# A change to a kernel

A Trainium2 kernel in Tile for eight cores. Each change is traced through the code before it is run; then its result is given, and at the end why.

## The inputs

From the reference program:

~~~python
D_MODEL = 1024
BATCH = 1
SEQ = 2048
DEPTH = 1
CHUNK = 64
Q_BLOCK = 128
MIX_WIDTH = D_MODEL
DIFF_WIDTH = MIX_WIDTH // 2
HGRN_WIDTH = MIX_WIDTH - DIFF_WIDTH
DIFF_HEAD_DIM = 64
DIFF_HEADS = DIFF_WIDTH // (2 * DIFF_HEAD_DIM)
HGRN_EXPAND = 128
HGRN_HEADS = HGRN_WIDTH // HGRN_EXPAND
HGRN_DK = HGRN_EXPAND
HGRN_DV = HGRN_WIDTH // HGRN_HEADS
D_FF = ((8 * D_MODEL + 3 * 256 - 1) // (3 * 256)) * 256
NORM_EPS = 1e-6
IN_WIDTHS = (
    2 * DIFF_HEADS * DIFF_HEAD_DIM,
    2 * DIFF_HEADS * DIFF_HEAD_DIM,
    DIFF_HEADS * 2 * DIFF_HEAD_DIM,
    HGRN_HEADS * HGRN_DK,
    HGRN_HEADS * HGRN_DK,
    HGRN_HEADS * HGRN_DV,
    HGRN_HEADS * HGRN_DV,
)
D_IN = sum(IN_WIDTHS)
SPLIT_POINTS = tuple(int(v) for v in np.cumsum(IN_WIDTHS)[:-1])
kernel_name = "hymba_diffattn_hgrn2_trunk"
_drawn_inputs = setup_float32
def setup_float32(seed: int = 0) -> dict:
    key = jax.random.key(0)
    ks = jax.random.split(key, 17)
    def normal(k, shape, scale):
        return jax.random.normal(k, shape, jnp.float32) * scale
    return {
        "x": normal(ks[0], (BATCH, SEQ, D_MODEL), 1.0),
        "attn_norm_g": 1.0 + normal(ks[1], (DEPTH, D_MODEL), 0.02),
        "w_in": normal(ks[2], (DEPTH, D_MODEL, D_IN), D_MODEL ** -0.5),
        "q_norm_g": 1.0 + normal(ks[3], (DEPTH, DIFF_HEAD_DIM), 0.02),
        "k_norm_g": 1.0 + normal(ks[4], (DEPTH, DIFF_HEAD_DIM), 0.02),
        "lambda_q1": normal(ks[5], (DEPTH, DIFF_HEAD_DIM), 0.1),
        "lambda_k1": normal(ks[6], (DEPTH, DIFF_HEAD_DIM), 0.1),
        "lambda_q2": normal(ks[7], (DEPTH, DIFF_HEAD_DIM), 0.1),
        "lambda_k2": normal(ks[8], (DEPTH, DIFF_HEAD_DIM), 0.1),
        "subln_g": 1.0 + normal(ks[9], (DEPTH, 2 * DIFF_HEAD_DIM), 0.02),
        "lower_bounds": normal(ks[10], (DEPTH, HGRN_HEADS * HGRN_DK), 0.1),
        "hgrn_norm_g": 1.0 + normal(ks[11], (DEPTH, HGRN_DV), 0.02),
        "w_out": normal(ks[12], (DEPTH, MIX_WIDTH, D_MODEL), MIX_WIDTH ** -0.5),
        "ffn_norm_g": 1.0 + normal(ks[13], (DEPTH, D_MODEL), 0.02),
        "w_gate": normal(ks[14], (DEPTH, D_MODEL, D_FF), D_MODEL ** -0.5),
        "w_up": normal(ks[15], (DEPTH, D_MODEL, D_FF), D_MODEL ** -0.5),
        "w_down": normal(ks[16], (DEPTH, D_FF, D_MODEL), D_FF ** -0.5),
    }
def setup_float32(seed=0):
    import zlib
    import numpy as np
    out = dict(_drawn_inputs(seed))
    spreads = {}
    factors = {'q_norm_g': 4.432,
     'k_norm_g': 5.52,
     'lambda_q1': 8.0,
     'lambda_k2': 2.952,
     'subln_g': 4.934,
     'hgrn_norm_g': 6.869,
     'ffn_norm_g': 4.325}
    for name, (base, spread) in spreads.items():
        noise = np.random.default_rng([zlib.crc32(name.encode()), seed]).standard_normal(out[name].shape)
        drawn = base * np.exp(spread * noise) if base else spread * noise
        out[name] = __import__('jax').numpy.asarray(drawn.astype(out[name].dtype))
    for name, factor in factors.items():
        out[name] = (out[name] * factor).astype(out[name].dtype)
    return out
def setup_inputs():
    return {k: jnp.asarray(v).astype(jnp.bfloat16) for k, v in setup_float32(0).items()}
~~~

## The kernel

This version passes the check below. Parts that the changes do not touch are left out, as marked.

~~~python
import math
import numpy as np
import ml_dtypes
from concourse import mybir
import concourse.bass as bass
AF = mybir.ActivationFunctionType
ALU = mybir.AluOpType
AX = mybir.AxisListType
BF = mybir.dt.bfloat16
F16 = mybir.dt.float16
F32 = mybir.dt.float32
U16 = mybir.dt.uint16
EPS = 1e-6
BIG = 30000.0
GROUPS = [list(range(8))]
READY = (7.9, 8.8, 16.0)
def input_shard_spec():
    return {"x": (None, ("core_a", "core_b", "hbm"), None)}
def _tables():
    s = np.arange(128)[:, None]
    t = np.arange(128)[None, :]
    def level(m):
        return (s // (2 * m) == t // (2 * m)) & (s % (2 * m) < m) & (t % (2 * m) >= m)
# ... lines 24 to 50 left out
class _Op:
    def __init__(self, eng, cost, fn, deps, prio, alloc, free):
        self.eng, self.cost, self.fn, self.deps, self.prio = eng, cost, fn, deps, prio
        self.alloc, self.free, self.start, self.end, self.on = alloc, free, None, None, None
        self.root, self.bank = self, None
class _Plan:
    LAT = {"PE": 0.2, "ACT": 0.13, "DVE": 0.13, "POOL": 0.15, "EXT": 0.0}
    def __init__(self, limits, banks):
        self.ops, self.limits, self.idle = [], limits, list(banks)
    def op(self, eng, cost, fn, deps=(), prio=0.0, alloc=None, free=None):
        if isinstance(eng, str):
            eng, cost = (eng,), (cost,)
        o = _Op(eng, cost, fn, [d for d in deps if d is not None], prio, alloc, free)
        self.ops.append(o)
        return o
    def run(self, avail):
# ... lines 67 to 71 left out
        while todo:
            for r in sorted([r for r in releases if r[0] <= t], key=lambda r: r[0]):
                releases.remove(r)
                used[r[1].alloc] -= 1
                self.idle.append(r[1].bank)
            horizon = []
            progressed = False
            for o in todo:
# ... lines 80 to 84 left out
                for e, c in zip(o.eng, o.cost):
# ... lines 86 to 89 left out
                    else:
                        horizon.append(at)
                if best is None:
                    continue
# ... lines 94 to 97 left out
                if o.alloc:
                    used[o.alloc] += 1
                    o.bank = self.idle.pop(0)
                for f in o.free or ():
                    releases.append((o.end + 0.1, f))
                todo.remove(o)
                done.append(o)
                progressed = True
                break
# ... lines 107 to 113 left out
def kernel(tc, ins, outs):
    nc = tc.nc
    out = outs[0]
    T = {k: nc.inline_tensor(v, name="tab_" + k) for k, v in _tables().items()}
    W_WO, W_WG, W_R1, W_T, W_R3, W_M = 0, 16384, 61440, 106496, 118784, 163840
    A_X, A_HT = W_M, W_M + 4096
    A_KA, A_QA, A_VA = W_M + 8192, W_M + 16384, W_M + 20480
    A_Z = W_M + 24640 + 32
    A_Z = (A_Z + 31) // 32 * 32
    A_MIX = A_HT
    with (
        tc.tile_pool(name="const", bufs=1) as cp,
        tc.tile_pool(name="small", bufs=4) as sp,
        tc.tile_pool(name="map", bufs=1) as mp,
        tc.tile_pool(name="ps", bufs=1, space=bass.MemoryType.PSUM) as pp,
    ):
        def psum(i, shape, dt=F32):
            return pp.tile(shape, dt, name=f"bank{i}", offset=i * 2048)
        def dep(inst, on):
            tc.add_manual_dep(inst.ins, on.ins.name, mybir.DependencyInfo(mybir.DependencyClass.Sync, mybir.DependencyReason.DATA),
                              reason="queue order")
        def behind(inst, on):
            tc.add_manual_dep(inst.ins, on.ins.name, mybir.DependencyInfo(mybir.DependencyClass.NoSync, mybir.DependencyReason.DATA),
                              reason="issue order")
        def at(shape, dt, off, name):
            return mp.tile(shape, dt, name=name, offset=off)
        chain = []
        def wload(dst, src, after=None):
            d = nc.sync.dma_start(out=dst, in_=src)
            if len(chain) >= 3:
                dep(d, chain[-3])
            if after is not None:
                dep(d, after)
            chain.append(d)
        onesb = cp.tile([128, 128], BF, name="onesb")
        nc.vector.memset(onesb[:], 1.0)
        zb = cp.tile([128, 512], BF, name="zb")
# ... lines 151 to 154 left out
        xt = at([128, 2, 1024], BF, A_X, "xt")
        xd = ins["x"][0].rearrange("(t p) d -> p t d", p=128)
        nc.sync.dma_start(out=xt[:, 0], in_=xd[:, 0])
        nc.sync.dma_start(out=xt[:, 1], in_=xd[:, 1])
        nc.scalar.preload_act_table_set("natural_log_exp_and_others")
        def cload(name, shape, dt, src, eng=None):
            t = cp.tile(shape, dt, name=name)
            (eng or nc.gpsimd).dma_start(out=t[:], in_=src)
            return t
        idh = cload("idh", [128, 128], F16, T["idh"][:], nc.scalar)
        ag = cload("ag", [128, 8], BF, ins["attn_norm_g"][0].rearrange("(k p) -> p k", p=128), nc.scalar)
        wid = ins["w_in"][0].rearrange("(k p) e -> p k e", p=128)
        NQ, NK, NV, NQR, NF, NI, NG = range(7)
        slot = {}
        place = {NK: 5, NQ: 6, NV: 0, NF: 1, NQR: 2, NG: 3, NI: 4}
        order = [NK, NQ, NV, NQR, NG, NF, NI]
        def win_load(n, after=None):
            for hf in range(2):
                wload(slot[n][:, hf * 4:hf * 4 + 4], wid[:, hf * 4:hf * 4 + 4, n * 512:(n + 1) * 512], after=after if hf == 0 else None)
        for n in order:
            slot[n] = at([128, 8, 512], BF, W_R1 + place[n] * 8192, f"win{n}")
            if n in (NK, NQ, NV, NQR):
                win_load(n)
        KA = at([128, 2, 2048], F16, A_KA, "KA")
        QA = at([128, 2, 1024], F16, A_QA, "QA")
        pk = cload("pk", [128, 1024], U16, T["pk"][:], nc.scalar)
        blk, idb, nidh, m0 = (pk[:, i * 128:(i + 1) * 128].bitcast(d) for i, d in enumerate([BF, BF, F16, BF]))
        mk = pk[:, 512:1024].rearrange("p (l n) -> p l n", l=4)
        qg = cp.tile([128, 1], BF, name="qg")
        kg = cp.tile([128, 1], BF, name="kg")
        for g, n in ((kg, "k_norm_g"), (qg, "q_norm_g")):
            for j in range(2):
                nc.gpsimd.dma_start(out=g[j * 64:j * 64 + 64, :], in_=ins[n][0].rearrange("(p o) -> p o", o=1))
        lamv = cp.tile([128, 4, 64], BF, name="lamv")
        for i, n in enumerate(["lambda_q1", "lambda_q2", "lambda_k1", "lambda_k2"]):
            nc.gpsimd.dma_start(out=lamv[:, i], in_=ins[n][0:1, :].to_broadcast([128, 64]))
        sg = cload("sg", [128, 1], BF, ins["subln_g"][0].rearrange("(p o) -> p o", o=1))
        hg = cload("hg", [128, 1], BF, ins["hgrn_norm_g"][0].rearrange("(p o) -> p o", o=1))
        fg = cload("fg", [128, 8], BF, ins["ffn_norm_g"][0].rearrange("(k p) -> p k", p=128))
        pid = nc.gpsimd.partition_id()
        wt = cp.tile([128, 72], F32, name="wt")
        nc.gpsimd.dma_start(out=wt[:], in_=T["wt"][bass.ds(pid, 1), :].to_broadcast([128, 72]))
        VA = at([128, 16, 130], BF, A_VA, "VA")
        eps64 = cp.tile([128, 1], F32, name="eps64")
        nc.vector.memset(eps64[:], 64 * EPS)
        eps = cp.tile([128, 1], F32, name="eps")
        nc.vector.memset(eps[:], EPS)
        scm = cp.tile([128, 4, 256], BF, name="scm")
        nc.gpsimd.memset(scm[:], 1.0)
        nc.gpsimd.memset(scm[:, :, 0:1], 0.0)
        agf = cp.tile([128, 8], F32, name="agf")
        nc.scalar.copy(agf[:], ag[:])
        hT = at([128, 8, 256], F16, A_HT, "hT")
        for t in range(2):
            junk = at([128, 1024], BF, W_R3 + t * 2048, f"junk{t}")
            xn = at([128, 1024], F16, W_R3 + 4096 + t * 2048, f"xn{t}")
            ss = sp.tile([128, 1], F32, name="ss")
            nc.scalar.activation(junk[:], xt[:, t], AF.Square, accum_out=ss[:])
            ln = sp.tile([128, 1], F32, name="ln")
            nc.scalar.activation(ln[:], ss[:], AF.Ln, scale=1.0 / 1024, bias=eps[:])
            rs = sp.tile([128, 1], F32, name="rs")
            nc.scalar.activation(rs[:], ln[:], AF.Exp, scale=-0.5)
            nc.vector.tensor_scalar(xn[:], xt[:, t], rs[:], None, op0=ALU.mult)
            pt = psum(1 + t, [128, 8, 128], F16)
            for k in range(8):
# ... lines 220 to 225 left out
        kgf = cp.tile([128, 1], F32, name="kgf")
        qgf = cp.tile([128, 1], F32, name="qgf")
        with tc.issue_after(hev.ins):
# ... lines 229 to 231 left out
            nc.vector.memset(KA[64:128], 0.0)
        nc.gpsimd.dma_start(out=KA[64:81], in_=T["ka"][bass.ds(pid, 1)].rearrange("o r j n -> (o r) j n"))
        nc.gpsimd.dma_start(out=QA[64:81], in_=T["qa"][:])
        ET = mybir.EngineType
        order_guard = tc.manual_schedule(engines={ET.PE, ET.Activation, ET.DVE, ET.Pool})
        order_guard.__enter__()
        R = W_R3
        mixT = at([128, 8, 256], BF, A_MIX, "mixT")
        bc = at([128, 4, 256], F32, R, "bc")
        kh = at([128, 4, 256], BF, R + 20480, "kh")
        qh = at([128, 4, 256], BF, R + 22528, "qh")
        gT = at([128, 4, 256], BF, R + 24576, "gT")
        vh = at([128, 2, 512], BF, R + 26624, "vh")
        fa = at([128, 4, 256], F32, R + 28672, "fa")
        fb = at([128, 4, 256], F32, R + 32768, "fb")
        def fl(t):
            return t[:].rearrange("p a b -> p (a b)")
        sc0 = at([128, 4, 256], BF, R + 14336, "sc0")
        sc1 = at([128, 4, 128], BF, R + 16384, "sc1")
        odT = at([128, 8, 128], BF, W_T + 8192, "odT")
        plan = _Plan(dict(s1=3, s2=3, po=2, pj=4, hg=2, mm=2, wo=4), [0, 3, 4, 5, 6, 7, 1, 2])
        X = plan.op
        B = {}
        now = [None]
        def bank(key, shape, dt=F32):
            B[key] = psum(now[0].bank, shape, dt)
            return B[key]
        corder = [7, 0, 6, 1, 5, 2, 4, 3]
        LEAD = 14
        def qcol(c):
            return slice(c * 128, (c + 1) * 128)
        ksrc = at([128, 8, 256], F16, A_Z, "ksrc")
        qsrc = at([128, 8, 128], F16, A_Z + 4096, "qsrc")
        vsrc = at([128, 8, 2, 130], BF, A_Z + 6144, "vsrc")
        nlam = cp.tile([128, 1], F32, name="nlam")
        sgf = cp.tile([128, 1], F32, name="sgf")
        hgf = cp.tile([128, 1], F32, name="hgf")
        lam_init = 0.8 - 0.6 * math.exp(-0.3 * 0)
        h_in = [X("EXT", READY[t], lambda e: None) for t in range(2)]
        c_in = X("EXT", READY[2], lambda e: None)
        ones_ = X("POOL", 0.06, lambda e: nc.gpsimd.memset(vsrc[:, :, :, 128:130], 1.0), [], -20000)
        def kproj(half, t):
            def fn(e):
                ps = bank((NK, half), [128, 2, 256]) if t == 0 else B[NK, half]
                tk = slice(t * 128, (t + 1) * 128)
                for m in range(2):
                    c = (half * 2 + m) * 128
                    for k in range(8):
                        nc.tensor.matmul(ps[:, m, tk], slot[NK][:, k, c:c + 128], hT[:, k, tk], start=(k == 0), stop=(k == 7))
            return fn
        def qk_norm(n, half, src, prio):
            o = W_R3 + 8192 + half * 6144
            key = (n, half)
            def sqf(e):
                B["nsq", n, half] = at([128, 2, 256], BF, o, f"sq{n}{half}")
                nc.scalar.activation(B["nsq", n, half][:], B[key][:], AF.Square)
            def p2f(e):
                p2 = bank(("np2", n, half), [128, 512])
                nc.tensor.matmul(p2[:], blk, B["nsq", n, half][:].rearrange("p a b -> p (a b)"), start=True, stop=True)
            def lnf(e):
                rt = B["nrt", n, half] = at([128, 2, 256], F32, o + 2048, f"rt{n}{half}")
                sc_, bi = (1.0 / 64, eps) if n == NK else (1.0, eps64)
                nc.scalar.activation(rt[:].rearrange("p a b -> p (a b)"), B["np2", n, half][:], AF.Ln, scale=sc_, bias=bi[:])
            def exf(e):
                nc.scalar.activation(B["nrt", n, half][:], B["nrt", n, half][:], AF.Exp, scale=-0.5)
            def outf(e):
                hs = slice(half * 2, half * 2 + 2)
                if n == NK:
                    dst, g = ksrc[:].rearrange("p (h r) n -> p h r n", r=2)[:, hs, 0], kgf
                else:
                    dst, g = qsrc[:].rearrange("p (h r) n -> p h (r n)", r=2)[:, hs], qgf
                nc.vector.scalar_tensor_tensor(dst, B[key][:], g[:], B["nrt", n, half][:], op0=ALU.mult, op1=ALU.mult)
            a_ = X("ACT", 0.48, sqf, [src], prio)
            b_ = X("PE", 0.27, p2f, [a_], prio, alloc="mm")
            c_ = X("ACT", 0.57, lnf, [b_], prio, free=[b_])
            d_ = X("ACT", 0.52, exf, [c_], prio)
            e_ = X("DVE", 0.67, outf, [d_], prio, free=[src.root])
            nrm.append(d_)
            if n == NQ:
                return e_
            kv = ksrc[:].rearrange("p (h r) n -> p h r n", r=2)
            hs = slice(half * 2, half * 2 + 2)
            return X("DVE", 0.2, lambda e: nc.vector.tensor_copy(kv[:, hs, 1], kv[:, hs, 0]), [e_], prio)
        nrm = []
        k0_ = [X("PE", 1.05, kproj(h_, 0), [h_in[0]], -30000 + h_, alloc="pj") for h_ in range(2)]
        k1_ = [X("PE", 1.05, kproj(h_, 1), [h_in[1], k0_[h_]], -29900 + h_) for h_ in range(2)]
        for h_ in range(2):
            k1_[h_].root = k0_[h_]
        kd = [qk_norm(NK, h_, k1_[h_], -32000 + h_) for h_ in range(2)]
        xg = {}
        def ksend(e):
            xg["cm"] = tc.collective(replica_groups=GROUPS, shared_outs=[KA[0:64], QA[0:64], VA[:]], sems=3)
            xg["cc"] = cc = xg["cm"].__enter__()
            xg["k"] = sum(cc.remote_dma_broadcast_einops(KA[0:64, j].rearrange("p (r n) -> p r n", r=8), ksrc[j * 64:j * 64 + 64],
                                                         remote_sem=cc.sems[0], rearrange="R p S n -> S p R n") for j in range(2))
            win_load(NG, cc.last_trigger)
        def qsend(e):
            cc = xg["cc"]
            xg["q"] = sum(cc.remote_dma_broadcast_einops(QA[0:64, j].rearrange("p (r n) -> p r n", r=8), qsrc[j * 64:j * 64 + 64],
                                                         remote_sem=cc.sems[1], rearrange="R p S n -> S p R n") for j in range(2))
            win_load(NF, cc.last_trigger)
        def vsendf(e):
            cc = xg["cc"]
            xg["v"] = cc.remote_dma_broadcast_einops(VA[:].rearrange("p (r j) n -> p r (j n)", r=8), vsrc[:].rearrange("p s j n -> p s (j n)"),
                                                     remote_sem=cc.sems[2], rearrange="R p S n -> S p R n")
            win_load(NI, cc.last_trigger)
            wod = ins["w_out"][0].rearrange("(k p) e -> p k e", p=128)
            for k in range(0, 8, 2):
                wload(wo[:, k:k + 2], wod[:, k:k + 2], after=None)
        def waitx(e):
            cc = xg["cc"]
            cc.wait_inc(cc.sems[0], xg["k"], acquire=[KA[0:64]])
            cc.wait_inc(cc.sems[1], xg["q"], acquire=[QA[0:64]])
        def waitv(e):
            cc = xg["cc"]
            cc.wait_inc(cc.sems[2], xg["v"], acquire=[VA[:]])
            xg["cm"].__exit__(None, None, None)
        ks_ = X("POOL", 0.1, ksend, kd, -32000)
        def proj_t(n, half, prio):
            key = (n, half)
            prev = None
            for q in range(4):
                def fn(e, q=q):
                    ps = bank(key, [128, 2, 256]) if q == 0 else B[key]
                    m = q // 2
                    c = (half * 2 + m) * 128
                    for k in range(q % 2 * 4, q % 2 * 4 + 4):
                        nc.tensor.matmul(ps[:, m], slot[n][:, k, c:c + 128], hT[:, k], start=(k == 0), stop=(k == 7))
                last, prev = prev, X("PE", 0.525, fn, [prev], prio, alloc="pj" if q == 0 else None)
                prev.root = last.root if last else prev
            return prev
        qd = [qk_norm(NQ, h_, proj_t(NQ, h_, -28000 + h_), -31000 + h_) for h_ in range(2)]
        qs_ = X("POOL", 0.1, qsend, qd + [ks_], -31000)
        def lamf(e):
            lp = sp.tile([128, 2, 64], F32, name="lp", bufs=1)
            nc.vector.tensor_mul(lp[:], lamv[:, 0:2], lamv[:, 2:4])
            xg["ls"] = sp.tile([128, 2], F32, name="ls")
            nc.vector.reduce_sum(xg["ls"][:], lp[:], axis=AX.X)
            nc.vector.tensor_scalar(sgf[:], sg[:], 1.0 - lam_init, None, op0=ALU.mult)
            nc.vector.tensor_copy(hgf[:], hg[:])
        def lef(e):
            xg["le"] = sp.tile([128, 2], F32, name="le")
            nc.scalar.activation(xg["le"][:], xg["ls"][:], AF.Exp)
        l1_ = X("DVE", 0.55, lamf, [c_in], -25000)
        l2_ = X("ACT", 0.1, lef, [l1_], -25000)
        l3_ = X("DVE", 0.07, lambda e: nc.vector.scalar_tensor_tensor(
            nlam[:], xg["le"][:, 1:2], -lam_init, xg["le"][:, 0:1], op0=ALU.add, op1=ALU.subtract), [l2_], -25000)
        def proj_n(n, t, prio):
            pv_ = None
            for q in range(4):
                def fn(e, q=q):
                    ps = bank((n, t), [128, 512]) if q == 0 else B[n, t]
                    for k in range(q * 2, q * 2 + 2):
                        nc.tensor.matmul(ps[:], hT[:, k, t * 128:(t + 1) * 128], slot[n][:, k], start=(k == 0), stop=(k == 7))
                last, pv_ = pv_, X("PE", 0.526, fn, [pv_], prio, alloc="pj" if q == 0 else None)
                pv_.root = last.root if last else pv_
            return pv_
        vv = vsrc[:].rearrange("p (h r) j n -> p h r j n", r=2)
        vd = []
        for t in range(2):
            p = proj_n(NV, t, -27000 + t)
            a_ = X(("DVE", "ACT"), (0.6, 0.5), lambda e, t=t: (e.copy if e is nc.scalar else e.tensor_copy)(
                vv[:, :, 0, t, 0:128], B[NV, t][:].rearrange("p (h n) -> p h n", h=4)), [p], -30000, free=[p.root])
            vd.append(X("DVE", 0.2, lambda e, t=t: nc.vector.tensor_copy(vv[:, :, 1, t, 0:128], vv[:, :, 0, t, 0:128]), [a_], -30000))
        vs_ = X("POOL", 0.1, vsendf, vd + [qs_, ones_], -30000)
        qa_fly = X("EXT", 4.0, lambda e: None, [qs_])
        va_fly = X("EXT", 4.0, lambda e: None, [vs_])
        qa_in = X("POOL", 0.1, waitx, [qa_fly, vs_], -20000)
        va_in = X("POOL", 0.1, waitv, [va_fly, qa_in], -20000)
        ka_in = qa_in
        prev = l2_
        qh_, g_ = [], []
        for n, dst, lst in ((NQR, qh, qh_), (NG, gT, g_)):
            for half in range(2):
                p = proj_t(n, half, -9000 + half if n == NQR else -8900 + half)
                prev = X("ACT", 0.48 + (1.3 if not qh_ else 0), lambda e, n=n, dst=dst, half=half: nc.scalar.activation(
                    dst[:, half * 2:half * 2 + 2], B[n, half][:], AF.Silu), [p, prev] + nrm, -9000, free=[p.root])
                lst.append(prev)
        tbl = X("ACT", 1.3, lambda e: nc.scalar.preload_act_table_set("natural_log_exp_and_others"), [prev], -9000)
        fbs, bcs, fas = [], [], []
        for half in range(2):
            hs = slice(half * 2, half * 2 + 2)
            p = proj_t(NF, half, -3000 + half)
            c_ = X("DVE", 0.6, lambda e, half=half, hs=hs: nc.vector.tensor_scalar_max(fa[:, hs], B[NF, half][:], -16.0), [p], -9000, free=[p.root])
            e_ = X("ACT", 0.48, lambda e, hs=hs: nc.scalar.activation(fb[:, hs], fa[:, hs], AF.Exp, scale=-1.0), [c_, tbl], -9000)
            l_ = X("ACT", 0.48, lambda e, hs=hs: nc.scalar.activation(fb[:, hs], fb[:, hs], AF.Ln, bias=1.0), [e_], -9000)
            bcs.append(X("DVE", 1.1, lambda e, hs=hs: nc.vector.tensor_tensor_scan(
                bc[:, hs].rearrange("p a b -> p (a b)"), scm[:, hs].rearrange("p a b -> p (a b)"),
                fb[:, hs].rearrange("p a b -> p (a b)"), 0.0, op0=ALU.mult, op1=ALU.add), [l_], -9000))
            fas.append(X("POOL", 1.22, lambda e, hs=hs: nc.gpsimd.tensor_add(fa[:, hs], fa[:, hs], fb[:, hs]), [l_], -9000))
        zs = X("POOL", 0.9, lambda e: [nc.gpsimd.memset(z, 0.0) for z in (sc0[:, :, 0:128], sc1[:])], kd + qd, -8000)
        def dlf(e):
            B["Dl"] = at([128, 4, 256], F32, R + 32768, "Dl")
            e.tensor_sub(B["Dl"][:], bc[:], bc[:, :, 255:256].to_broadcast([128, 4, 256]))
        El = at([128, 4, 256], BF, A_Z, "El")
        kl = at([128, 4, 256], BF, W_T + 10240, "kl")
        kt = at([128, 2, 4, 128], BF, W_T + 5120, "kt")
        dl_ = X(("DVE", "POOL"), (1.14, 2.3), dlf, bcs + fas, -8500)
        kh_ = X("ACT", 0.95, lambda e: nc.scalar.activation(kh[:], fa[:], AF.Exp, scale=-1.0), fas, -8500)
        el_ = X("ACT", 0.95, lambda e: nc.scalar.activation(El[:], B["Dl"][:], AF.Exp), [dl_], -8500)
        vh_ = []
        for t in range(2):
            pv_ = proj_n(NI, t, -2500 + t)
            vh_.append(X(("ACT", "DVE"), (0.48, 0.6), lambda e, t=t: (e.copy if e is nc.scalar else e.tensor_copy)(vh[:, t], B[NI, t][:]), [pv_], -4000, free=[pv_.root]))
        s2n = [(c, k0, j) for c in corder for k0 in range(0, 2 * c + 2, 4) for j in range(2)]
        at_unit = {}
        for n, u in enumerate(s2n):
            at_unit.setdefault(u[0], n)
        qa_ok = {}
        n1 = 0
        mh_hist = []
        for c in corder:
            n = 256 * (c + 1)
            parts = (n + 511) // 512
            pr1 = 10.0 * (n1 - LEAD) if n1 >= 0 else 0
            mpl, mh = [], []
            red = []
            for pi in range(parts):
                for j in range(2):
                    k0 = pi * 512
                    kn = min(512, n - k0)
                    def mmf(e, c=c, j=j, k0=k0, kn=kn):
                        S = bank(("s1", c, j, k0), [128, 512])
                        nc.tensor.matmul(S[:, 0:kn], QA[:, j, qcol(c)], KA[:, j, k0:k0 + kn], start=True, stop=True)
                    def rdf(e, c=c, j=j, k0=k0, kn=kn, pi=pi, mp=mpl):
                        if not mp:
                            mp.append(sp.tile([128, 2, 4], F32, name="mpt"))
                        nc.vector.reduce_max(mp[0][:, j, pi:pi + 1], B["s1", c, j, k0][:, 0:kn], axis=AX.X)
                    pr_ = 10.0 * (n1 - LEAD) if n1 >= LEAD else -3500 + n1
                    n1 += 1
                    m_ = X("PE", 0.263 * kn / 512, mmf, [ka_in, qa_in], pr_, alloc="s1")
                    red.append(X("DVE", 0.065 + 0.533 * kn / 512, rdf, [m_], pr_, free=[m_]))
            def mhf(e, mp=mpl, mh=mh, parts=parts):
                mh.append(sp.tile([128, 2], F16, name="mh"))
                nc.vector.reduce_max(mh[0][:], mp[0][:, :, 0:parts], axis=AX.X)
            def pmf(e, c=c, mh=mh):
                pm = bank(("pm", c), [128, 2, 128])
                for jj in range(2):
                    nc.tensor.matmul(pm[64:65, jj], mh[0][:, jj:jj + 1], nidh, start=True, stop=True)
            pr_ -= 50
            if pr_ < 0:
                pr_ -= 3500
            a_ = X("DVE", 0.08, mhf, red, pr_)
            b_ = X("PE", 0.14, pmf, [a_], pr_, alloc="mm")
            qa_ok[c] = X("ACT", 0.265, lambda e, c=c: nc.scalar.copy(QA[64:65, :, qcol(c)], B["pm", c][64:65]), [b_], pr_, free=[b_])
        pvs = []
        od_ = []
        for n, (c, k0, j) in enumerate(s2n):
            nk = 2 * (c + 1)
            kn = min(4, nk - k0)
            def exf(e, c=c, k0=k0, j=j, kn=kn, n=n):
                B["P", n] = at([128, 4, 128], BF, W_T + (n % 5) * 1024, f"P{c}{j}{k0}")
                nc.scalar.activation(B["P", n][:, 0:kn], B["s2", c, k0, j][:, 0:kn], AF.Exp)
            def s2f(e, c=c, k0=k0, j=j, kn=kn):
                S = bank(("s2", c, k0, j), [128, 4, 128])
                for k in range(kn):
                    nc.tensor.matmul(S[:, k], KA[:, j, (k0 + k) * 128:(k0 + k + 1) * 128], QA[:, j, qcol(c)], start=True, stop=True)
            def pvf(e, c=c, k0=k0, j=j, kn=kn, n=n, nk=nk):
                if (k0, j) == (0, 0):
                    bank(("po", c), [128, 2, 256])
                po = B["po", c]
                for k in range(kn):
                    kb = k0 + k
                    nc.tensor.matmul(po[:, j, 0:130], B["P", n][:, k], VA[:, kb], start=(kb == 0 and j == 0), stop=(kb == nk - 1 and j == 1))
            pr_ = 10.0 * n
            m_ = X("PE", 0.066 * kn, s2f, [qa_ok[c]], pr_, alloc="s2")
            e_ = X("ACT", 0.05 + 0.107 * kn, exf,
                   [m_, tbl] + ([pvs[n - 5]] if n >= 5 else []), pr_, free=[m_])
            last = pvs[-1:]
            pvs.append(X("PE", 0.068 * kn, pvf, [e_, va_in] + pvs[-1:], pr_ - 25, alloc="po" if (k0, j) == (0, 0) else None))
            if (k0, j) != (0, 0):
                pvs[-1].root = last[0].root
            if k0 + kn == nk and j == 1:
                t_ = {}
                def f0(e, c=c, t_=t_):
                    t_["r"] = sp.tile([128, 2], F32, name="r")
                    nc.vector.reciprocal(t_["r"][:], B["po", c][:, :, 128])
                def f1(e, c=c, t_=t_):
                    t_["c1"] = sp.tile([128, 1], F32, name="c1")
                    nc.vector.tensor_mul(t_["c1"][:], t_["r"][:, 1:2], nlam[:])
                def f2(e, c=c, t_=t_):
                    t_["o0"] = sp.tile([128, 128], F32, name="o0", bufs=2)
                    if e is nc.scalar:
                        nc.scalar.mul(t_["o0"][:], B["po", c][:, 0, 0:128], t_["r"][:, 0:1])
                    else:
                        nc.vector.tensor_scalar(t_["o0"][:], B["po", c][:, 0, 0:128], t_["r"][:, 0:1], None, op0=ALU.mult)
                def f3(e, c=c, t_=t_):
                    t_["od"] = sp.tile([128, 128], F32, name="od", bufs=2)
                    nc.vector.scalar_tensor_tensor(t_["od"][:], B["po", c][:, 1, 0:128], t_["c1"][:], t_["o0"][:], op0=ALU.mult, op1=ALU.add)
                def f4(e, t_=t_):
                    t_["ss"] = sp.tile([128, 1], F32, name="ss2")
                    jk = sp.tile([128, 128], BF, name="jk", bufs=2)
                    nc.scalar.activation(jk[:], t_["od"][:], AF.Square, accum_out=t_["ss"][:])
                def f5(e, t_=t_):
                    t_["ln"] = sp.tile([128, 1], F32, name="ln2")
                    nc.scalar.activation(t_["ln"][:], t_["ss"][:], AF.Ln, scale=1.0 / 128, bias=eps[:])
                def f6(e, t_=t_):
                    t_["rs"] = sp.tile([128, 1], F32, name="rs2")
                    nc.scalar.activation(t_["rs"][:], t_["ln"][:], AF.Exp, scale=-0.5)
                def f7(e, t_=t_):
                    t_["on"] = sp.tile([128, 128], BF, name="on", bufs=3)
                    e.tensor_scalar(t_["on"][:], t_["od"][:], t_["rs"][:], None, op0=ALU.mult)
                def f8(e, c=c, t_=t_):
                    pt = bank(("pt", c), [128, 128], BF)
                    nc.tensor.transpose(pt[:], t_["on"][:], idb)
                def f9(e, c=c):
                    if e is nc.scalar:
                        nc.scalar.mul(odT[:, c], B["pt", c][:], sgf[:])
                    else:
                        nc.vector.tensor_scalar(odT[:, c], B["pt", c][:], sgf[:], None, op0=ALU.mult)
                q = pr_ - 60
                x0 = X("DVE", 0.08, f0, [pvs[-1]], q)
                x1_ = X("DVE", 0.07, f1, [x0], q)
                x2 = X(("ACT", "DVE"), (0.25, 0.26), f2, [x0], q)
                x3 = X("DVE", 0.263, f3, [x1_, x2], q, free=[pvs[-1].root])
                x4 = X("ACT", 0.3, f4, [x3], q)
                x5 = X("ACT", 0.19, f5, [x4], q)
                x6 = X("ACT", 0.1, f6, [x5], q)
                x7 = X("DVE", 0.2, f7, [x6], q)
                x8 = X("PE", 0.07, f8, [x7], q, alloc="mm")
                od_.append(X(("DVE", "ACT"), (0.19, 0.25), f9, [x8], q, free=[x8]))
        KL = [at([128, 1024], BF, R + 4096 + i * 4096, f"KL{i}") for i in range(2)]
        QL = [at([128, 1024], BF, R + 6144 + i * 4096, f"QL{i}") for i in range(2)]
# ... lines 555 to 558 left out
        LV = [4, 128, 8, 64, 32, 16]
        lev = {}
        def lv_geom(i):
            m = LV[i]
            nb = 1024 // (2 * m) if m > 4 else 128
            return m, nb, 1024 // nb, fl(bc).rearrange("p (n w) -> p n w", n=nb)
        def lv_exp(i):
            m, nb, w, b3 = lv_geom(i)
            E = at([128, nb, w], BF, R + 36864 + (i % 2) * 4096, f"E{i}")
            nc.scalar.activation(E[:], lev[i][0][:], AF.Exp)
            lev[i].append(E)
            if m == 4:
                E2 = at([128, nb, w], BF, R + 36864 + 2048 + (i % 2) * 4096, f"F{i}")
                nc.scalar.activation(E2[:], lev[i][0][:], AF.Exp, scale=-1.0)
                lev[i].append(E2)
        hp_ = [0.0]
        def hx(eng, cost, fn, deps=(), alloc=None, free=None, step=7.0, lift=0.0):
            hp_[0] += step
            return X(eng, cost, fn, deps, hp_[0] - lift, alloc, free)
        def diff_on(i):
            m, nb, w, b3 = lv_geom(i)
            def fn(e):
                D = at([128, nb, w], F32, R + 28672 + (i % 2) * 4096, f"D{i}")
                if m > 4:
                    lo, up = slice(0, m), slice(m, 2 * m)
                    rf = b3[:, :, m - 1:m].to_broadcast([128, nb, m])
                    e.tensor_sub(D[:, :, lo], b3[:, :, lo], rf)
                    e.tensor_sub(D[:, :, up], rf, b3[:, :, up])
                else:
                    e.tensor_sub(D[:], b3, b3[:, :, 3:4].to_broadcast([128, nb, w]))
                lev[i] = [D]
            return fn
        def mul_half(i, q):
            m, nb, w, b3 = lv_geom(i)
            def fn(e):
                buf, src = ((KL, kh), (QL, qh))[q]
                dst, a3 = (x.rearrange("p (n w) -> p n w", n=nb) for x in (buf[i % 2][:], fl(src)))
                sl = slice(0, 8) if m == 4 else (slice(0, m), slice(m, 2 * m))[q]
                e.tensor_mul(dst[:, :, sl], a3[:, :, sl], lev[i][-1 if q else 1][:, :, sl])
            return fn
        ex, mu, mmx, df, evs = {}, {}, {}, {}, [zs]
        def lv_head(i):
            m = LV[i]
            df[i] = hx(("POOL", "DVE"), (1.9, 1.14), diff_on(i), bcs + [kh_, el_] + ([ex[i - 2]] if i >= 2 else []), step=2)
            ex[i] = hx("ACT", 1.9 if m == 4 else 0.95, lambda e, i=i: lv_exp(i), [df[i], tbl] + ([*mu[i - 2]] if i >= 2 else []), step=2)
            mu[i] = [hx(("DVE", "POOL"), (0.6, 2.1) if m == 4 else (0.34, 1.1), mul_half(i, q), [ex[i], kh_] + qh_ + (mmx[i - 2] if i >= 2 else []), step=2)
                     for q in range(2)]
        def lv_tail(i):
            m = LV[i]
            mmx[i] = []
            for t in range(1 if m == 128 else 2):
                def fm(e, t=t):
# ... lines 611 to 613 left out
                    if m <= 8 or m == 128:
                        qs = slice(128, 256) if m == 128 else slice(o, o + 128)
                        for h in range(4):
                            nc.tensor.matmul(ps[:, h], K4[:, h, o:o + 128], Q4[:, h, qs], start=True, stop=True)
# ... lines 618 to 622 left out
                def fe(e, t=t):
                    ps = B["hg", i, t]
                    cp_ = e.copy if e is nc.scalar else e.tensor_copy
                    if m == 128:
                        cp_(sc0[:, :, 128:256], ps[:])
                    elif m <= 8:
                        nc.vector.copy_predicated(sct[t], mk[:, 3 if m == 4 else 2].unsqueeze(1).to_broadcast([128, 4, 128]), ps[:])
                    else:
                        for b0 in range(0, 128, 2 * m):
                            cp_(sct[t][b0:b0 + m, :, b0 + m:b0 + 2 * m], ps[b0:b0 + m, :, 0:m])
                a_ = hx("PE", 0.27, fm, mu[i], alloc="hg", step=2)
                mmx[i].append(a_)
                if m <= 8:
                    eng, cost = "DVE", 0.61
                elif m == 128:
                    eng, cost = ("ACT", "DVE"), (0.48, 0.6)
                else:
                    k_ = 64 // m
                    eng, cost = ("ACT", "DVE"), (k_ * (0.06 + 0.003 * m), k_ * (0.12 + 0.003 * m))
                evs.append(hx(eng, cost, fe, [a_, zs] + evs[-1:], free=[a_], step=2))
        lv_head(0)
        kl_ = hx(("DVE", "POOL"), (0.6, 2.2), lambda e: e.tensor_mul(kl[:], kh[:], El[:]), [kh_, el_])
        lv_tail(0)
        lv_head(1)
        def trf(e):
            pt = bank("klT", [128, 2, 4, 128], BF)
            for t in range(2):
                for h in range(4):
                    nc.tensor.transpose(pt[:, t, h], kl[:, h, t * 128:(t + 1) * 128], idb)
        tr_ = hx("PE", 0.53, trf, [kl_], alloc="hg")
        kt_ = hx(("DVE", "ACT"), (0.6, 0.95), lambda e: (e.copy if e is nc.scalar else e.tensor_copy)(kt[:], B["klT"][:]), [tr_], free=[tr_])
        lv_tail(1)
        def uf(e):
            pu = bank("pu", [128, 4, 128])
            for h in range(4):
                for t in range(2):
                    nc.tensor.matmul(pu[:, h], kt[:, t, h], vh[:, t, h * 128:(h + 1) * 128], start=(t == 0), stop=(t == 1))
        u_ = hx("PE", 0.53, uf, [kt_] + vh_, alloc="hg")
        us = at([128, 520], U16, A_Z + 8352, "us")
        us0 = hx(("ACT", "DVE"), (0.48, 0.6), lambda e: (e.copy if e is nc.scalar else e.tensor_copy)(
            us[:, 0:512].bitcast(BF), B["pu"][:].rearrange("p a b -> p (a b)")), [u_], free=[u_], lift=60)
        us1 = hx(("DVE", "POOL"), (0.07, 0.1), lambda e: e.tensor_copy(us[:, 512:520].bitcast(F32), bc[:, :, 255]), bcs)
        ug = {}
        def sendf(e):
            UG = ug["t"] = at([128, 8, 520], U16, A_Z, "UG")
            ug["cm"] = tc.collective(replica_groups=GROUPS, shared_outs=[UG[:]], sems=1)
            ug["cc"] = cc = ug["cm"].__enter__()
            ug["inc"] = cc.remote_dma_broadcast_einops(UG[:], us[:], remote_sem=cc.sems[0], repeat="R p f -> S p R f")
        def waitf(e):
            ug["cc"].wait_inc(ug["cc"].sems[0], ug["inc"], acquire=[ug["t"][:]])
            ug["cm"].__exit__(None, None, None)
        snd = hx("POOL", 0.1, sendf, [us0, us1], lift=60)
        fly = X("EXT", 7.0, lambda e: None, [snd])
        ugw = hx("POOL", 0.05, waitf, [fly])
        lv_head(2)
        lv_tail(2)
        lv_head(3)
        pr = sp.tile([128, 4, 8, 8], F32, name="pr", bufs=1)
        sm = sp.tile([128, 4, 8], F32, name="sm", bufs=1)
        wj = sp.tile([128, 4, 8], F32, name="wj", bufs=1)
        def prf(e):
            Bv = ug["t"][:, :, 512:520].bitcast(F32).rearrange("p i h -> p h i")
            for h in range(4):
                e.tensor_mul(pr[:, h], Bv[:, h].unsqueeze(1).to_broadcast([128, 8, 8]),
                             wt[:, 0:64].rearrange("p (j i) -> p j i", j=8))
        pr_x = hx(("POOL", "DVE"), (1.25, 0.6), prf, [ugw])
        def smf(e):
            nc.vector.reduce_sum(sm[:], pr[:], axis=AX.X)
            nc.vector.tensor_add(sm[:], sm[:], wt[:, 64:72].unsqueeze(1).to_broadcast([128, 4, 8]))
# ... lines 692 to 698 left out
        def uwf(e, j):
            if "uw" not in ug:
                ug["uw"] = at([128, 7, 4, 128], BF, R + 28672, "uw")
            e.tensor_mul(ug["uw"][:, j], ug["t"][:, j, 0:512].bitcast(BF).rearrange("p (h n) -> p h n", h=4),
                         wj[:, :, j:j + 1].to_broadcast([128, 4, 128]))
# ... lines 704 to 707 left out
        qb_ = hx(("POOL", "DVE"), (2.2, 0.6), lambda e: e.tensor_mul(qb[:], qh[:], Eb[:]), [eb_] + qh_, step=2)
        def sinf(e):
            ps = bank("psS", [128, 512])
            for j in range(7):
                nc.tensor.matmul(ps[:], idb, ug["uw"][:, j].rearrange("p h n -> p (h n)"), start=(j == 0), stop=(j == 6))
# ... lines 713 to 717 left out
            def sqf(e, hp=hp):
                B["sq", hp] = at([128, 2, 256], BF, R + 36864 + hp * 4096, f"osq{hp}")
                nc.scalar.activation(B["sq", hp][:], B["ho", hp][:], AF.Square)
            def lnf(e, hp=hp):
                rt = B["rt", hp] = at([128, 2, 256], F32, R + 36864 + 1024 + hp * 4096, f"ort{hp}")
                nc.scalar.activation(rt[:].rearrange("p a b -> p (a b)"), B["p2", hp][:], AF.Ln, scale=1.0 / 128, bias=eps[:])
            def of(e, hp=hp):
                po = bank(("ho", hp), [128, 2, 256])
                for hh in range(2):
                    h = hp * 2 + hh
                    nc.tensor.matmul(po[:, hh], vh[:, 0, h * 128:(h + 1) * 128], sc0[:, h], start=True, stop=False)
                    nc.tensor.matmul(po[:, hh, 128:256], vh[:, 1, h * 128:(h + 1) * 128], sc1[:, h], start=False, stop=False)
                    nc.tensor.matmul(po[:, hh], S_in[:, h], qb[:, h], start=False, stop=True)
            def nf(e, hp=hp):
                p2 = bank(("p2", hp), [128, 512])
                nc.tensor.matmul(p2[:], onesb[:], B["sq", hp][:].rearrange("p a b -> p (a b)"), start=True, stop=True)
# ... lines 734 to 738 left out
            g2 = hx(("POOL", "DVE"), (1.1, 0.6), lambda e, hp=hp: e.tensor_mul(B["rt", hp][:], B["rt", hp][:], gT[:, hp * 2:hp * 2 + 2]), [e_] + g_)
            hout.append(hx("DVE", 0.67, lambda e, hp=hp: nc.vector.scalar_tensor_tensor(
                mixT[:, 4 + hp * 2:6 + hp * 2], B["ho", hp][:], hgf[:], B["rt", hp][:], op0=ALU.mult, op1=ALU.mult), [g2], free=[o_]))
        wo = at([128, 8, 1024], BF, W_WO, "wo")
        def wo_x(ps, t, hf, ks):
            sl = slice(hf * 512, (hf + 1) * 512)
            for k in ks:
                if k < 0:
                    nc.tensor.matmul(ps[:], idb, xt[:, t, sl], start=True, stop=False)
                else:
                    nc.tensor.matmul(ps[:], mixT[:, k, t * 128:(t + 1) * 128], wo[:, k, sl], start=False, stop=(k == 3))
# ... lines 750 to 752 left out
                def wof(e, t=t, hf=hf, k=k):
                    if k < 0:
                        bank(("wo", t, hf), [128, 512])
                        B["bi", t, hf] = now[0].bank
                    ps = B["wo", t, hf]
                    wo_x(ps, t, hf, [k])
# ... lines 759 to 775 left out
        with tc.collective(replica_groups=GROUPS, shared_outs=[mixT[:, 0:4]], sems=1) as cc:
# ... lines 777 to 783 left out
            S4 = [[B["wo", t, hf] for hf in range(2)] for t in range(2)]
            cc.wait_inc(cc.sems[0], inc, acquire=[mixT[:, 0:4]])
        for k in range(0, 22, 2):
            wload(wd[:, k:k + 2], wdd[:, k:k + 2], after=odsend)
# ... lines 788 to 793 left out
        def norm_scale(t):
            junk = at([128, 1024], BF, W_T + t * 2048, f"junkf{t}")
            ss = sp.tile([128, 2], F32, name="ssf")
            bb = sp.tile([128, 1], F32, name="bbf")
            ln = sp.tile([128, 1], F32, name="ln")
            rs = sp.tile([128, 1], F32, name="rs")
# ... lines 800 to 809 left out
        def turn_mm(xn, i):
            pt = psum(i, [128, 4, 128], BF)
            for k in range(4):
                nc.tensor.transpose(pt[:, k], xn[:, k * 128:(k + 1) * 128], idb)
            return pt
        def turn_out(t, hf, pt):
            ks = slice(hf * 4, hf * 4 + 4)
            nc.vector.tensor_mul(h2T[:, t, ks], pt[:], fg[:, ks].unsqueeze(2).to_broadcast([128, 4, 128]))
        outv = out[0].rearrange("(r t p) c -> t p r c", r=8, t=2)
        ff = [at([128, 22, 128], BF, A_KA + t * 5632, f"ff{t}") for t in range(2)]
        PB = [(b1, b2), (b0, b3)]
        turn = [0]
        def ffn_mm(t, f0):
            fn = min(4, 22 - f0)
            ps = []
            for w, i in zip((wg, wu), PB[turn[0] % 2]):
                ps.append(psum(i, [128, 4, 128]))
                for f in range(fn):
                    fc = slice((f0 + f) * 128, (f0 + f + 1) * 128)
                    for k in range(8):
                        nc.tensor.matmul(ps[-1][:, f], w[:, k, fc], h2T[:, t, k], start=(k == 0), stop=(k == 7))
            return ps
        def ffn_act(t, f0, ps):
            fn = min(4, 22 - f0)
            sl = at([128, 4, 128], BF, W_T + 8192 + turn[0] % 2 * 1024, f"sl{t}{f0}")
            turn[0] += 1
            nc.scalar.activation(sl[:, 0:fn], ps[0][:, 0:fn], AF.Silu)
            nc.vector.tensor_mul(ff[t][:, f0:f0 + fn], ps[1][:, 0:fn], sl[:, 0:fn])
# ... lines 838 to 853 left out
        for t in range(2):
# ... lines 855 to 860 left out
            with tc.collective(replica_groups=GROUPS, shared_outs=[e[:] for e in ev], sems=len(ev)) as cc:
                for i, (c0, c1) in enumerate(pieces):
                    w = c1 - c0
                    S = psum(sum(S4i, [])[i if t else 2 + i], [128, w])[:]
# ... lines 865 to 868 left out
                    inc = cc.remote_dma_broadcast_einops(ev[i][:], y[:], remote_sem=cc.sems[i], repeat="R p f -> S p R f")
                    cc.wait_inc(cc.sems[i], inc, acquire=[ev[i][:]])
                    nc.sync.dma_start(out=outv[t][:, :, c0:c1], in_=ev[i][:])
~~~

## The check

Each version is built for the chip and then run in the instruction-level simulator with its race detector on. The run must end, and the outputs must be finite and agree with the reference within bounds. A version can fail by a data race, a semaphore race, a deadlock, NaN or inf, wrong values, a read of memory that it has not written, or a refusal by the build. The simulator fills memory that was never written with NaN and refuses most reads of bytes that still belong to an earlier tile. Tile gives a tile its slot at its first write; tiles of one tag take their slots in the order in which the code first writes them, while other ready work may be reordered; a deadlock over slots is found when the kernel is built.

## Change 1, to the kernel above

~~~diff
--- before.py
+++ after.py
@@ -167,13 +167,13 @@
         NQ, NK, NV, NQR, NF, NI, NG = range(7)
         slot = {}
         place = {NK: 5, NQ: 6, NV: 0, NF: 1, NQR: 2, NG: 3, NI: 4}
-        order = [NK, NQ, NV, NQR, NG, NF, NI]
+        order = [NK, NQ, NF, NQR, NG, NV, NI]
         def win_load(n, after=None):
             for hf in range(2):
                 wload(slot[n][:, hf * 4:hf * 4 + 4], wid[:, hf * 4:hf * 4 + 4, n * 512:(n + 1) * 512], after=after if hf == 0 else None)
         for n in order:
             slot[n] = at([128, 8, 512], BF, W_R1 + place[n] * 8192, f"win{n}")
-            if n in (NK, NQ, NV, NQR):
+            if n in (NK, NQ, NF, NQR):
                 win_load(n)
         KA = at([128, 2, 2048], F16, A_KA, "KA")
         QA = at([128, 2, 1024], F16, A_QA, "QA")
@@ -262,7 +262,7 @@
             return slice(c * 128, (c + 1) * 128)
         ksrc = at([128, 8, 256], F16, A_Z, "ksrc")
         qsrc = at([128, 8, 128], F16, A_Z + 4096, "qsrc")
-        vsrc = at([128, 8, 2, 130], BF, A_Z + 6144, "vsrc")
+        vsrc = at([128, 8, 2, 130], BF, W_T, "vsrc")
         nlam = cp.tile([128, 1], F32, name="nlam")
         sgf = cp.tile([128, 1], F32, name="sgf")
         hgf = cp.tile([128, 1], F32, name="hgf")
@@ -329,12 +329,12 @@
             cc = xg["cc"]
             xg["q"] = sum(cc.remote_dma_broadcast_einops(QA[0:64, j].rearrange("p (r n) -> p r n", r=8), qsrc[j * 64:j * 64 + 64],
                                                          remote_sem=cc.sems[1], rearrange="R p S n -> S p R n") for j in range(2))
-            win_load(NF, cc.last_trigger)
+            win_load(NV, cc.last_trigger)
+            win_load(NI, cc.last_trigger)
         def vsendf(e):
             cc = xg["cc"]
             xg["v"] = cc.remote_dma_broadcast_einops(VA[:].rearrange("p (r j) n -> p r (j n)", r=8), vsrc[:].rearrange("p s j n -> p s (j n)"),
                                                      remote_sem=cc.sems[2], rearrange="R p S n -> S p R n")
-            win_load(NI, cc.last_trigger)
             wod = ins["w_out"][0].rearrange("(k p) e -> p k e", p=128)
             for k in range(0, 8, 2):
                 wload(wo[:, k:k + 2], wod[:, k:k + 2], after=None)
@@ -389,7 +389,7 @@
         vv = vsrc[:].rearrange("p (h r) j n -> p h r j n", r=2)
         vd = []
         for t in range(2):
-            p = proj_n(NV, t, -27000 + t)
+            p = proj_n(NV, t, -7000 + t)
             a_ = X(("DVE", "ACT"), (0.6, 0.5), lambda e, t=t: (e.copy if e is nc.scalar else e.tensor_copy)(
                 vv[:, :, 0, t, 0:128], B[NV, t][:].rearrange("p (h n) -> p h n", h=4)), [p], -30000, free=[p.root])
             vd.append(X("DVE", 0.2, lambda e, t=t: nc.vector.tensor_copy(vv[:, :, 1, t, 0:128], vv[:, :, 0, t, 0:128]), [a_], -30000))
@@ -399,6 +399,18 @@
         qa_in = X("POOL", 0.1, waitx, [qa_fly, vs_], -20000)
         va_in = X("POOL", 0.1, waitv, [va_fly, qa_in], -20000)
         ka_in = qa_in
+        fbs, bcs, fas = [], [], []
+        for half in range(2):
+            hs = slice(half * 2, half * 2 + 2)
+            p = proj_t(NF, half, -9500 + half)
+            c_ = X("DVE", 0.6, lambda e, half=half, hs=hs: nc.vector.tensor_scalar_max(fa[:, hs], B[NF, half][:], -16.0), [p], -9000, free=[p.root])
+            e_ = X("ACT", 0.48, lambda e, hs=hs: nc.scalar.activation(fb[:, hs], fa[:, hs], AF.Exp, scale=-1.0), [c_], -9000)
+            l_ = X("ACT", 0.48, lambda e, hs=hs: nc.scalar.activation(fb[:, hs], fb[:, hs], AF.Ln, bias=1.0), [e_], -9000)
+            bcs.append(X("DVE", 1.1, lambda e, hs=hs: nc.vector.tensor_tensor_scan(
+                bc[:, hs].rearrange("p a b -> p (a b)"), scm[:, hs].rearrange("p a b -> p (a b)"),
+                fb[:, hs].rearrange("p a b -> p (a b)"), 0.0, op0=ALU.mult, op1=ALU.add), [l_], -9000))
+            nrm.append(l_)
+            fas.append(X("POOL", 1.22, lambda e, hs=hs: nc.gpsimd.tensor_add(fa[:, hs], fa[:, hs], fb[:, hs]), [l_], -9000))
         prev = l2_
         qh_, g_ = [], []
         for n, dst, lst in ((NQR, qh, qh_), (NG, gT, g_)):
@@ -408,17 +420,6 @@
                     dst[:, half * 2:half * 2 + 2], B[n, half][:], AF.Silu), [p, prev] + nrm, -9000, free=[p.root])
                 lst.append(prev)
         tbl = X("ACT", 1.3, lambda e: nc.scalar.preload_act_table_set("natural_log_exp_and_others"), [prev], -9000)
-        fbs, bcs, fas = [], [], []
-        for half in range(2):
-            hs = slice(half * 2, half * 2 + 2)
-            p = proj_t(NF, half, -3000 + half)
-            c_ = X("DVE", 0.6, lambda e, half=half, hs=hs: nc.vector.tensor_scalar_max(fa[:, hs], B[NF, half][:], -16.0), [p], -9000, free=[p.root])
-            e_ = X("ACT", 0.48, lambda e, hs=hs: nc.scalar.activation(fb[:, hs], fa[:, hs], AF.Exp, scale=-1.0), [c_, tbl], -9000)
-            l_ = X("ACT", 0.48, lambda e, hs=hs: nc.scalar.activation(fb[:, hs], fb[:, hs], AF.Ln, bias=1.0), [e_], -9000)
-            bcs.append(X("DVE", 1.1, lambda e, hs=hs: nc.vector.tensor_tensor_scan(
-                bc[:, hs].rearrange("p a b -> p (a b)"), scm[:, hs].rearrange("p a b -> p (a b)"),
-                fb[:, hs].rearrange("p a b -> p (a b)"), 0.0, op0=ALU.mult, op1=ALU.add), [l_], -9000))
-            fas.append(X("POOL", 1.22, lambda e, hs=hs: nc.gpsimd.tensor_add(fa[:, hs], fa[:, hs], fb[:, hs]), [l_], -9000))
         zs = X("POOL", 0.9, lambda e: [nc.gpsimd.memset(z, 0.0) for z in (sc0[:, :, 0:128], sc1[:])], kd + qd, -8000)
         def dlf(e):
             B["Dl"] = at([128, 4, 256], F32, R + 32768, "Dl")
@@ -427,8 +428,8 @@
         kl = at([128, 4, 256], BF, W_T + 10240, "kl")
         kt = at([128, 2, 4, 128], BF, W_T + 5120, "kt")
         dl_ = X(("DVE", "POOL"), (1.14, 2.3), dlf, bcs + fas, -8500)
-        kh_ = X("ACT", 0.95, lambda e: nc.scalar.activation(kh[:], fa[:], AF.Exp, scale=-1.0), fas, -8500)
-        el_ = X("ACT", 0.95, lambda e: nc.scalar.activation(El[:], B["Dl"][:], AF.Exp), [dl_], -8500)
+        kh_ = X("ACT", 0.95, lambda e: nc.scalar.activation(kh[:], fa[:], AF.Exp, scale=-1.0), fas + [tbl], -8500)
+        el_ = X("ACT", 0.95, lambda e: nc.scalar.activation(El[:], B["Dl"][:], AF.Exp), [dl_, tbl], -8500)
         vh_ = []
         for t in range(2):
             pv_ = proj_n(NI, t, -2500 + t)
@@ -496,7 +497,7 @@
             pr_ = 10.0 * n
             m_ = X("PE", 0.066 * kn, s2f, [qa_ok[c]], pr_, alloc="s2")
             e_ = X("ACT", 0.05 + 0.107 * kn, exf,
-                   [m_, tbl] + ([pvs[n - 5]] if n >= 5 else []), pr_, free=[m_])
+                   [m_, tbl, vs_] + ([pvs[n - 5]] if n >= 5 else []), pr_, free=[m_])
             last = pvs[-1:]
             pvs.append(X("PE", 0.068 * kn, pvf, [e_, va_in] + pvs[-1:], pr_ - 25, alloc="po" if (k0, j) == (0, 0) else None))
             if (k0, j) != (0, 0):
~~~

### Trace

1. Hunks in order.
 - `order` and the up-front loads: win tiles NF, NQR loaded at the start; NV no longer.
 - `vsrc` offset goes from A_Z+6144 to W_T; shape [128, 8, 2, 130] BF unchanged.
 - `qsend` now loads NV and NI, `vsendf` loads only `wo`; sems 0 to 2 of the first collective unchanged.
 - NV projection priority -27000 to -7000 ("pj" banks).
 - The NF block (fa, fb, bc) moves before the Silu block, at -9500; `tbl` leaves `e_`, and `l_` joins `nrm`.
 - `kh_` and `el_` gain `tbl`; `exf` of the P tiles gains `vs_`.

2. Bytes of the new `vsrc`. One partition takes 8*2*130*2 = 4160 bytes, so it covers 106496 to 110656. The win tiles stand at 61440 + place*8192: NK (place 5) is 102400 to 110592, NQ (place 6) is 110592 to 118784. The new tile therefore covers the upper half of NK's weights and 64 bytes of NQ's. P tiles at `W_T + (n % 5) * 1024` cover 106496 to 111616, so all five meet it. `kt` starts at W_T+5120, `odT` at W_T+8192, `kl` at W_T+10240: all clear of 4160.

3. Can a write of `vsrc` destroy NK weights still to be read? The first write is `ones_`, a Pool memset with no deps at -20000. In the plan it can start ahead of the last NQ matmuls. Its trace position is thus probably before the last NQ matmuls. The win tile already owns those bytes from its load. A tile gets its slot at its first write, and an overlapping tile must have been released, which depends on all accessors of NK and NQ, the later matmuls included. So the memset should be held until the last NQ matmul, not overwrite.

4. Does that hold close a cycle? Pool is in manual order, so `ksend` stands behind the memset. What does NQ's last matmul need? Its load is second in `order`, on nc.sync with no `after`; hT comes from ACT, DVE and PE before the guard; its banks are "pj" with limit 4, two for K and two for Q, so Q needs no bank freed by anyone. K's norm runs on ACT, PE and DVE. None of these stands behind a Pool instruction of the plan. NG's load waits on `ksend`'s trigger, but NG's matmuls come after Q's on PE by priority (-8900 against -28000). No cycle on per-engine order; the cost is a later K send. How the builder treats a held first write in a manual order is not printed, so some risk stays here.

5. Is every `vsrc` byte written before the send? The memset fills columns 128:130 for all 8 and both j. For t = 0 and 1, `a_` fills r = 0 and the second copy fills r = 1, columns 0:128. `vs_` depends on `vd` and `ones_`. Complete.

6. P tiles over `vsrc`. `exf` for n = 0 writes W_T..W_T+1024. It lists `vs_`, so it is traced after the broadcast that reads `vsrc`; the slot then waits for that reader. n = 4 touches bytes 4096 to 4160 and has the same dep; n = 5 on also waits for `pvs[n - 5]`. The s2 input already hangs on `qa_in`, which depends on `vs_`. Does the V broadcast wait on any exp? `vd` hangs on NV's projection only, so no cycle.

7. What the old place would have met: `us` at A_Z+8352 lies in A_Z+6144..10304, and `us1` depends only on `bcs`, now early. The move takes this overlap away. `El` at A_Z still lies over `ksrc`; `el_` follows `tbl`, after all Silus, and `ksend` depends only on `kd`, so the send is traced first. UG at A_Z follows `us0`, hence `kl_`, the reader of `El`.

8. Weight loads against their readers. NF is loaded before the plan, so `proj_t(NF)` at -9500 has data. NV is loaded in `qsend`, which needs Q's norms. Could PE take NV before Q's `p2f`, making NV wait for a trigger that waits for PE? Ahead of NV come NF, NQR and NG, about 4.2 each in plan time, while `p2f` at -31000 is ready within about 1 after a Q half. So `qsend` is traced well before NV's first matmul. NI (-2500) comes later still. `wload` chains by `chain[-3]`, all earlier loads; NG waits `ksend`, NV and NI wait `qsend`, `wo` follows. None of these loads waits on V.

9. The moved NF block. `fa` (R+28672) and `fb` (R+32768) are clear of the norm temporaries, which end at R+18432. `bc` at R..R+4096 lies over junk and xn, read before hT is complete, and NF reads hT. `Dl` over `fb` depends on `bcs + fas`. The lambdas bind `half` and `hs` as defaults; `fas`, `bcs` and `nrm` are defined before use. Operands of `tensor_scalar_max` (PSUM in, SBUF out on DVE) and of the Pool add (SBUF only) are unchanged, and the Trainium skill's PSUM page forbids GpSimd PSUM access, which none of these makes.

10. Activation tables. `e_` and `l_` without `tbl` use the set preloaded at the start; each Silu depends on `nrm`, which now holds both `l_`, and `kh_`, `el_`, `exf` and `lv_exp` depend on `tbl`. The Trainium skill's ScalarE page warns that a function missing from the active set gives a wrong result silently, but says the back end puts in a load where one is needed. The order here is consistent anyway.

11. Two collectives. `sendf` opens the second; `waitv` closes the first. Let V's projection end at T: `vs_` is near T+1 and `va_in` near T+5.1. NI's 4.2 ends no earlier than T+4.2, then come copy, `u_`, `us0`, `snd`, past T+6. The first closes before the second opens, though the margin is about 1 in plan time and `run` is partly left out. Semaphore increments and waits keep their pairing: sems[0] and sems[1] in `waitx`, sems[2] in `waitv`.

12. Weighing. No certain fault was found. The riskiest new access is the `ones_` memset into bytes of NK and NQ. It is closed by NK and NQ releasing only after their matmuls, none of which stands behind Pool. Should the builder not accept that held first write, a deadlock at build would be the failure met first. A pass is the likelier forecast.

Verdict before the run: it passes the check (chance of passing: 64 in 100).

### Result

The version passed the check.

## Why change 1 passed

A near version deadlocked:

~~~text
concourse.bass_interp.DeadlockException: Deadlock detected!
Tile us_260 (needed by I-508, InstTensorCopy from kernel.py::665) is waiting for a slot of tag 'offset=196864 bytes=1056 bufs=1 align_bytes=32' of pool 'map' (bufs=1); live tiles on the bytes of that tag's free slots: vsrc_246.
If tiles on the same bytes must be live at the same time, give one of them other bytes, for example with offset= or a larger ring window.
Core 0, ins I-510, InstTensorTensor from kernel.py::426 deadlocked waiting for instruction I-508, InstTensorCopy from kernel.py::665 to start in instruction I-510
[cut]
~~~

From that version to this one:

~~~diff
--- before.py
+++ after.py
@@ -263,5 +263,5 @@
         ksrc = at([128, 8, 256], F16, A_Z, "ksrc")
         qsrc = at([128, 8, 128], F16, A_Z + 4096, "qsrc")
-        vsrc = at([128, 8, 2, 130], BF, A_Z + 6144, "vsrc")
+        vsrc = at([128, 8, 2, 130], BF, W_T, "vsrc")
         nlam = cp.tile([128, 1], F32, name="nlam")
         sgf = cp.tile([128, 1], F32, name="sgf")
@@ -498,5 +498,5 @@
             m_ = X("PE", 0.066 * kn, s2f, [qa_ok[c]], pr_, alloc="s2")
             e_ = X("ACT", 0.05 + 0.107 * kn, exf,
-                   [m_, tbl] + ([pvs[n - 5]] if n >= 5 else []), pr_, free=[m_])
+                   [m_, tbl, vs_] + ([pvs[n - 5]] if n >= 5 else []), pr_, free=[m_])
             last = pvs[-1:]
             pvs.append(X("PE", 0.068 * kn, pvf, [e_, va_in] + pvs[-1:], pr_ - 25, alloc="po" if (k0, j) == (0, 0) else None))
~~~

The easiest place to break was `us1`. It writes `us[:, 512:520]` and depends only on `bcs`, and this change moves the block that makes `bcs` ahead of the Silus, with the V projection now at -7000.

A_Z is 188512. At its old place `vsrc` covered 194656 to 198816, while `us` starts at 196864, the offset in the message. In the near version the copy I-508 therefore needed bytes that `vsrc` still held, and `vsrc` is released only after the V broadcast reads it. Likely `us1`, which may run on DVE or Pool, stood in its manually ordered queue ahead of `vsendf` itself or of work that it needs; `run` is partly left out, so that pair is inferred. The message does show I-510, the `e.tensor_sub` of `dlf`, stuck behind I-508.

The line `vsrc = at([128, 8, 2, 130], BF, W_T, "vsrc")` removes the overlap. The rule, from the message: tiles on the same bytes cannot be live together.

The new bytes, 106496 to 110656, meet NK, NQ and the P tiles. The memset waits for matmuls that need no Pool work of the plan. `[m_, tbl, vs_]` states that the exps follow the V send, which `qa_in` already implied through the scores.

In the earlier kernel NF ran at -3000, after V at -27000, so `us1` likely came after the send.

On a chip. No chip run of this version is shown, and a pass in the simulator leaves that open.

The trace in hindsight. The forecast was right. Step 7 holds the deciding point: it names `us` inside the old `vsrc` bytes and the early `us1`, though it stops at the overlap and does not follow it to a deadlock.

Step 9 is false in "lies over junk and xn": `bc` takes 4096 bytes, R to R+4096, which is `junk` alone; `xn` is R+4096 to R+8192.

The result settles the doubt of step 4 and step 12: the build took the memset into the bytes of the win tiles. That the memset is placed ahead of NQ's last matmuls still rests on `run`. It also agrees with step 11, whose margin of about 1 rests on `run`, partly left out; steps 3 and 8 use planned times for the same reason. Step 4 takes hT's producers partly from left-out lines.

To carry over. When work is moved earlier under a manual engine order, check each later first write that becomes ready with it, here `us1`, for bytes still held by a tile whose reader would be queued behind that write.
